# A change to a kernel

A Trainium2 kernel in Tile. Each change is traced through the code before it is run; then its result is given, and at the end why.

## The inputs

From the reference program:

~~~python
D_MODEL = 1024
BATCH = 1
SEQ = 256
DEPTH = 1
RET_HEADS = 4
RET_DV = D_MODEL // RET_HEADS
RET_DK = RET_DV // 2
RET_CHUNK = 128
SC_WIDTH = D_MODEL
CONV_WIDTH = 3
NSA_DH = 64
NSA_HEADS = D_MODEL // NSA_DH
NSA_KV_HEADS = 4
NSA_HPG = NSA_HEADS // NSA_KV_HEADS
CMP_BLOCK = 32
CMP_STRIDE = 16
CMP_HIDDEN = 256
SLC_BLOCK = 64
N_SELECT = 16
WINDOW = 512
Q_CHUNK = 64
D_FF = ((8 * D_MODEL // 3 + 127) // 128) * 128
N_BRANCH = 3
EPS = 1e-6
NEG = -1e30
FORCE = 1e6
RET_QK_W = RET_HEADS * RET_DK
RET_V_W = RET_HEADS * RET_DV
NSA_Q_W = NSA_HEADS * NSA_DH
NSA_KV_W = NSA_KV_HEADS * NSA_DH
IN_SPLITS = (RET_QK_W, RET_QK_W, RET_V_W, RET_V_W, SC_WIDTH, SC_WIDTH, SC_WIDTH,
             NSA_Q_W, 6 * NSA_KV_W, 3 * NSA_HEADS, N_BRANCH * D_MODEL)
IN_WIDTH = sum(IN_SPLITS)
IN_OFFSETS = tuple(np.cumsum(IN_SPLITS)[:-1].tolist())
kernel_name = 'hybrid_retention_shortconv_nsa_block'
_drawn_inputs = setup_inputs
def setup_inputs(seed: int = 0) -> dict:
    key = jax.random.key(seed)
    ks = jax.random.split(key, 17)
    nrm = jax.random.normal
    f32 = jnp.float32
    return {
        'x': nrm(ks[0], (BATCH, SEQ, D_MODEL), f32),
        'attn_norm_w': 1.0 + 0.02 * nrm(ks[1], (DEPTH, D_MODEL), f32),
        'w_in': nrm(ks[2], (DEPTH, D_MODEL, IN_WIDTH), f32) * D_MODEL ** -0.5,
        'ret_norm_w': 1.0 + 0.02 * nrm(ks[3], (DEPTH, RET_V_W), f32),
        'w_ret_out': nrm(ks[4], (DEPTH, RET_V_W, D_MODEL), f32) * RET_V_W ** -0.5,
        'sc_conv_w': nrm(ks[5], (DEPTH, CONV_WIDTH, SC_WIDTH), f32) * CONV_WIDTH ** -0.5,
        'w_sc_out': nrm(ks[6], (DEPTH, SC_WIDTH, D_MODEL), f32) * SC_WIDTH ** -0.5,
        'nsa_cmp_pos': 0.02 * nrm(ks[7], (DEPTH, 2, CMP_BLOCK, NSA_DH), f32),
        'nsa_cmp_w1': nrm(ks[8], (DEPTH, 2, CMP_BLOCK * NSA_DH, CMP_HIDDEN), f32) * (CMP_BLOCK * NSA_DH) ** -0.5,
        'nsa_cmp_w2': nrm(ks[9], (DEPTH, 2, CMP_HIDDEN, NSA_DH), f32) * CMP_HIDDEN ** -0.5,
        'w_nsa_out': nrm(ks[10], (DEPTH, NSA_Q_W, D_MODEL), f32) * NSA_Q_W ** -0.5,
        'w_mix_out': nrm(ks[11], (DEPTH, D_MODEL, D_MODEL), f32) * D_MODEL ** -0.5,
        'ffn_norm_w': 1.0 + 0.02 * nrm(ks[12], (DEPTH, D_MODEL), f32),
        'w_ffn_up': nrm(ks[13], (DEPTH, D_MODEL, 2 * D_FF), f32) * D_MODEL ** -0.5,
        'ffn_conv_w': nrm(ks[14], (DEPTH, CONV_WIDTH, 2 * D_FF), f32) * CONV_WIDTH ** -0.5,
        'w_ffn_down': nrm(ks[15], (DEPTH, D_FF, D_MODEL), f32) * D_FF ** -0.5,
        'final_norm_w': 1.0 + 0.02 * nrm(ks[16], (D_MODEL,), f32),
    }
def setup_inputs(seed=0):
    import zlib
    import numpy as np
    out = dict(_drawn_inputs(seed))
    spreads = {}
    factors = {'ret_norm_w': 8.0, 'nsa_cmp_pos': 39.574, 'ffn_norm_w': 4.457, 'final_norm_w': 8.161}
    for name, (base, spread) in spreads.items():
        noise = np.random.default_rng([zlib.crc32(name.encode()), seed]).standard_normal(out[name].shape)
        drawn = base * np.exp(spread * noise) if base else spread * noise
        out[name] = __import__('jax').numpy.asarray(drawn.astype(out[name].dtype))
    for name, factor in factors.items():
        out[name] = (out[name] * factor).astype(out[name].dtype)
    return out
~~~

## The kernel

This version passes the check below. Parts that the changes do not touch are left out, as marked.

~~~python
import math
from contextlib import ExitStack
import numpy as np
import concourse.bass as bass
import concourse.tile as tile
from concourse import mybir
from concourse._compat import with_exitstack
from concourse.masks import make_identity
F32 = mybir.dt.float32
F32R = mybir.dt.float32r
AF = mybir.ActivationFunctionType
OP = mybir.AluOpType
AX = mybir.AxisListType
PSUM = bass.MemoryType.PSUM
S = 256
D = 1024
KB = 8
NEG = -1e30
BIG = 3.0e38
EPS = 1e-6
NF = 22
RQ, RK, RV, RG = 0, 512, 1024, 2048
SB, SC, SX, NQ = 3072, 4096, 5120, 6144
KC, VC, KS, VS, KW, VW = 7168, 7424, 7680, 7936, 8192, 8448
NG, MG = 8704, 8752
CV_ATT, CV_RET, CV_FFN, CV_SC, CV_FC, CV_POS, CV_W2K, CV_W2V = 0, 8, 16, 24, 48, 180, 212, 468
CV_N = 596
# ... lines 28 to 57 left out
):
    nc = tc.nc
    V, A, T, G = nc.vector, nc.scalar, nc.tensor, nc.gpsimd
    def f32(ap):
        return ap.bitcast(F32)
    def pool(name, **kw):
        return tc.tile_pool(name=name, bufs=1, reuse_waits="tile", **kw)
    keep = ctx.enter_context(pool("keep"))
    wpool = ctx.enter_context(pool("wpool"))
    psum = ctx.enter_context(tc.tile_pool(name="psum", bufs=1, space=PSUM))
    mix_es = ctx.enter_context(ExitStack())
    def bank(tag):
        t = psum.tile([128, 512], F32, tag=tag, name=f"ps_{tag}", bufs=3 if tag == "mm" else 5)
        return t
    ident = keep.tile([128, 128], F32, name="ident")
    cvt = keep.tile([128, CV_N], F32, name="cvt")
    cmt = keep.tile([128, CM_N], F32, name="cmt")
# ... lines 75 to 81 stand in the diff
            self.raw, self.parts = [], []
        def load(self):
            for ap, n in self.srcs:
                r = wpool.tile([128, 1024], F32, tag="raw", name="raw", bufs=RAWB)
                nc.sync.dma_start(r[:, :n], ap)
# ... lines 87 to 96 stand in the diff
    def halves(name, i):
        w = wp[_INDEX[(name, i)]]
        return [(w[:, 0:1024], 1024), (w[:, 1024:2048], 1024)]
    def then(it, f, before=False):
        old = it.consume
        def go(parts):
            if before:
                f()
            old(parts)
            if not before:
                f()
        it.consume = go
        return it
    def piece(name, i, consume, **kw):
        return Item(halves(name, i), consume, **kw)
    def mm(o, l, r, start, stop):
        T.matmul(o, l, r, start=start, stop=stop, skip_group_check=True)
    def mm3(o, l, r, start, stop):
        (lh, ll), (rh, rl) = l, r
        mm(o, lh, rh, start, False)
        mm(o, lh, rl, False, False)
        mm(o, ll, rh, False, stop)
    pending = []
    def later(f):
        pending.append(f)
    def stream(items, gen=None, la=2, ls=1):
        n = len(items)
        for i in range(-la, n):
            if 0 <= i + la < n and not items[i + la].raw:
                items[i + la].load()
            if 0 <= i + ls < n and not items[i + ls].parts:
                items[i + ls].split()
            if i < 0:
                continue
            due = pending[:]
            pending.clear()
            items[i].consume(items[i].parts)
            for f in due:
                f()
# ... lines 136 to 150 stand in the diff
        ah, al = act
        st = {}
        def go(half):
            def run(parts):
                for t in range(2):
                    if half == 0:
                        st[t] = bank("mm")
                    for q, (hi, lo) in enumerate(parts):
                        for kk in range(2):
                            k = half * 4 + q * 2 + kk
                            c = slice(kk * 512, (kk + 1) * 512)
                            a = slice(t * 128, (t + 1) * 128)
                            mm3(st[t], (ah[:, k, a], al[:, k, a]), (hi[:, c], lo[:, c]), k == 0, k == KB - 1)
                    if half == 1:
                        evac(t, st[t])
            return run
# ... lines 167 to 173 stand in the diff
    xw = [yp.tile([128, KB, S], F32R, tag=n, name=n) for n in ("ynsah", "ynsal")]
    sq = yp.tile([128, KB, S], F32, tag="yscl", name="sq")
    attn_w = yp.tile([128, KB], F32, name="attn_w")
    nc.scalar.dma_start(attn_w, cv[:, CV_ATT : CV_ATT + KB])
    V.memset(mhalf, -0.5)
    warm = yp.tile([128, 2], F32, name="warm")
    A.activation(warm, mhalf, AF.Exp)
    V.memset(ones, 1.0)
    make_identity(nc, ident)
    def attw(k):
        return attn_w[:, k : k + 1]
    def head_load(c):
        nc.sync.dma_start(xT_s[:, 2 * c : 2 * c + 2, :], xT[:, 2 * c : 2 * c + 2, :])
    def head_chunk(c):
        for k in range(2 * c, 2 * c + 2):
            A.activation(xw[0][:, k, :], xT_s[:, k, :], AF.Copy, scale=attw(k))
            V.scalar_tensor_tensor(
                xw[1][:, k, :], xT_s[:, k, :], attw(k), f32(xw[0][:, k, :]), op0=OP.mult, op1=OP.subtract
            )
# ... lines 193 to 213 stand in the diff
            if k % 2 == 1:
                c = slice(k - 1, k + 1)
                A.copy(hT[0][:, c, :], xT_s[:, c, :])
                V.tensor_sub(hT[1][:, c, :], xT_s[:, c, :], f32(hT[0][:, c, :]))
    att_es = ExitStack()
    at = att_es.enter_context(pool("at"))
    kd = [at.tile([128, 4, 528], F32R, name=n) for n in ("kdh", "kdl")]
    vz = at.tile([128, 2, 2, 4, 128], F32R, name="vz")
    vbd = at.tile([128, 4, 4, 128], F32R, name="vbd")
    sg = at.tile([128, 2, 48], F32, name="sg")
    KCOL = {("ks", 1): 0, ("ks", 0): 128, ("kw", 0): 272, ("kw", 1): 400}
# ... lines 225 to 231 stand in the diff
            p4 = ps.rearrange("p (b t) -> p b t", b=2)
# ... lines 233 to 239 stand in the diff
            pos = cvt[:, CV_POS + 16 * kv : CV_POS + 16 * kv + 16]
            A.copy(bb[:, :, 0, 0, 15], pos)
            V.tensor_sub(bb[:, :, 1, 0, 15], pos, f32(bb[:, :, 0, 0, 15]))
            d5 = d.rearrange("p g (c l two) -> p l g c two", two=2, l=8)
            for i in range(2):
                src = d5[:, :, :, i : i + 15, 0]
                hi, lo = (bb[:, 8 * i : 8 * i + 8, x, :, 0:15] for x in range(2))
                A.copy(hi, src)
                V.tensor_sub(lo, src, f32(hi))
            blk[kv] = bb.rearrange("p l s g c -> p l (s g c)")
        return evac
    def key_evac(name):
        def evac(ps):
            p4 = ps.rearrange("p (b t) -> p b t", b=2)
            for par in range(2):
                r = slice(par * 64, par * 64 + 64)
                o = slice(64 - par * 64, 128 - par * 64)
                kv4 = [k.rearrange("p (b two) t -> p b two t", two=2) for k in kd]
                for t in range(2):
                    c = KCOL[(name, t)]
                    src = p4[r, :, t * 128 : (t + 1) * 128]
                    dst = [k[r, :, par, c : c + 128] for k in kv4]
                    A.copy(dst[0], src)
                    V.tensor_sub(dst[1], src, f32(dst[0]))
                c = min(KCOL[(name, t)] for t in range(2))
                for k in kv4:
                    nc.gpsimd.dma_start(k[o, :, par, c : c + 256], k[r, :, par, c : c + 256])
        return evac
    hid = {}
    def w1_consume(kv, half):
        def go(parts):
            if half == 0:
                hid[kv] = bank("aux")
            ps = hid[kv][:, 0:256]
            for q, (hi, lo) in enumerate(parts):
                for l in range(4):
                    lp = half * 8 + q * 4 + l
                    c = slice(l * 256, (l + 1) * 256)
                    mm(ps, blk[kv][:, lp, :], hi[:, c], lp == 0, False)
                    mm(ps, blk[kv][:, lp, :], lo[:, c], False, lp == 15)
            if half == 1:
                compress_act(kv, ps)
# ... lines 282 to 293 left out
        V.tensor_scalar(s1, s1, 0.044715, 1.0, op0=OP.mult, op1=OP.add)
        V.tensor_mul(s1, s1, z)
        A.activation(s1, s1, AF.Tanh, scale=a)
        V.scalar_tensor_tensor(s1, s1, 1.0, z, op0=OP.add, op1=OP.mult)
        later(lambda: compress_out(kv, s1))
    def compress_out(kv, th):
        pt = bank("aux")
# ... lines 301 to 333 left out
    def vv_evac(t, br, ps):
        rs = rs0[:, t : t + 1]
        pv = ps[:, 0:256].rearrange("p (g d) -> p g d", g=4)
        hi, lo = vz[:, t, br, :, 0:64], vz[:, t, br, :, 64:128]
        A.activation(hi, pv, AF.Copy, scale=rs)
        V.scalar_tensor_tensor(lo, pv, rs, f32(hi), op0=OP.mult, op1=OP.subtract)
    def vv_items():
        st = {}
        def go(ks, off):
            def run(parts):
# ... lines 344 to 346 left out
                for k in ks:
                    hi, lo = parts[k - off]
# ... lines 349 to 370 left out
        for ks in ([0], [1], [2, 3], [4, 5], [6, 7]):
# ... lines 372 to 376 left out
    def q_evac(g):
        def evac(ps):
            p4 = ps.rearrange("p (b t) -> p b t", b=2)
            qs = at.tile([128, 2, 2, S], F32R, tag="qs", name="qs", bufs=2)
            for par in range(2):
                r = slice(par * 64, par * 64 + 64)
                o = slice((1 - par) * 64, (1 - par) * 64 + 64)
                A.mul(qs[r, par], p4[r], 0.125)
                V.scalar_tensor_tensor(qs[o, par], p4[r], 0.125, f32(qs[r, par]), op0=OP.mult, op1=OP.subtract)
            qs_t[g] = qs
        return evac
    def soft_step(u, t, pr):
        g, par = u["g"], u["par"]
# ... lines 390 to 416 left out
        for r, src, c, n, mk in regs:
            V.tensor_tensor_reduce(
                p[:, c : c + n], src, cmt[:, mk : mk + n], -1.0, BIG, OP.add, OP.min, st[:, r : r + 1]
            )
        for r, src, c, n, mk in regs:
            pp = p[:, c : c + n]
            A.activation(pp, pp, AF.Exp, bias=st[:, r : r + 1], scale=-1.0, accum_out=sm[:, r : r + 1])
        V.reciprocal(sm, sm)
        V.tensor_mul(sm, sm, gv[:, t, g, par, pr, :])
        for r, src, c, n, mk in regs:
            pp, cf = p[:, c : c + n], sm[:, r : r + 1]
# ... lines 428 to 434 stand in the diff
                V.tensor_scalar(pp, pp, cf, None, op0=OP.mult)
    JOBS = [
        [(0, pr, t, (0 if t == 0 else 128), pr * 256 + t * 128) for pr in range(2) for t in range(2)],
        [(1, pr, t, (144 if t == 0 else 272), pr * 256 + t * 128) for pr in range(2) for t in range(2)],
        [(br, pr, 1, (0 if br == 0 else 400), br * 256 + pr * 128) for br in range(2) for pr in range(2)],
    ]
    def pt_step(u, j):
# ... lines 442 to 449 stand in the diff
    def av_step(u, j):
        g = u["g"]
        ph, pl = u.pop(j)
        if j == 0:
            u["og"] = bank("aux")
        og = u["og"]
        if j < 2:
            mm(og, vz[:, 0, j, g, :], ph, j == 0, False)
            mm(og, vz[:, 0, j, g, :], pl, False, False)
        else:
            o = og.rearrange("p (b t) -> p b t", b=2)[:, :, 128:256]
            for br in range(2):
                c = slice(br * 256, br * 256 + 256)
                for x in (ph, pl):
                    mm(o, vz[:, 1, br, g, :], x[:, c].rearrange("p (b t) -> p b t", b=2), False, False)
    def pc_step(u):
        if u["pcT"] is None:
            return
        pt = bank("aux")
# ... lines 469 to 473 left out
    def out_step(u):
        g, par, og = u["g"], u["par"], u["og"]
# ... lines 476 to 516 left out
        A.activation(o, z, AF.Copy, scale=w[2])
        V.scalar_tensor_tensor(o[:, 1:S], z[:, 0 : S - 1], w[1], o[:, 1:S], op0=OP.mult, op1=OP.add)
        V.scalar_tensor_tensor(o[:, 2:S], z[:, 0 : S - 2], w[0], o[:, 2:S], op0=OP.mult, op1=OP.add)
    def scx_evac(j):
        def evac(ps):
            sx = sc_tmp.tile([128, S], F32, tag="sx", name="sx", bufs=1)
            A.copy(sx, ps[:, S : 2 * S])
            V.tensor_mul(sx, ps[:, 0:S], sx)
            u = sc_tmp.tile([128, S], F32, tag="u", name="u", bufs=3)
            conv3(sx, [cvt[:, CV_SC + 8 * i + j : CV_SC + 8 * i + j + 1] for i in range(3)], u)
            sc_prod[j] = u
        return evac
    def sb_evac(i):
        def evac(ps):
            for b in range(2):
                j = 2 * i + b
                u = sc_prod[j]
                V.tensor_mul(u, ps[:, b * S : (b + 1) * S], u)
                A.copy(ysc[0][:, j, :], u)
                V.tensor_sub(ysc[1][:, j, :], u, f32(ysc[0][:, j, :]))
        return evac
    rsh = at.tile([128, 2], F32, name="rsh")
    def scx(j, **kw):
        return piece("scx", j, f_consume(hT, scx_evac(j)), **kw)
    def sbp(j, **kw):
        return piece("sb", j, f_consume(hT, sb_evac(j)), **kw)
    def nqp(g, **kw):
        return piece("nq", g, f_consume(hT, q_evac(g)), **kw)
    def head_rest():
        head_rstd()
# ... lines 547 to 554 stand in the diff
        piece("w1", 1, w1_consume(0, 1)),
        nqp(0),
        piece("w1", 2, w1_consume(1, 0)),
        scx(0),
        piece("w1", 3, w1_consume(1, 1)),
# ... lines 560 to 566 stand in the diff
    vv[1].load()
    head_load(2)
    head_load(3)
    nc.sync.dma_start(cvt, cv)
    nc.sync.dma_start(cmt, cm)
    head_chunk(0)
    vv[0].split()
    head_chunk(1)
    vv[1].split()
# ... lines 576 to 579 left out
    V.tensor_scalar(rethalf, cvt[:, CV_RET : CV_RET + 8], 0.5, None, op0=OP.mult)
    stream(items)
    ynsa = [yp.tile([128, KB, S], F32R, tag=n, name=n) for n in ("ynsah", "ynsal")]
    ysc = [yp.tile([128, KB, S], F32R, tag=n, name=n) for n in ("ysch", "yscl")]
    stream([sbp(0), scx(2)])
    assert not pending
    splitters.pop()
    cp_es.close()
# ... lines 588 to 625 stand in the diff
    aw_es.close()
# ... lines 627 to 633 stand in the diff
    rct = rp.tile([128, 1536], F32, name="rct")
    nc.scalar.dma_start(rct, rc)
# ... lines 636 to 667 stand in the diff
            A.copy(hi, ps)
            V.tensor_sub(lo, ps, f32(hi))
        return evac
    def rg_evac(c):
        def evac(t, ps):
            g = gg[(t, c)]
            A.activation(g, ps, AF.Tanh, scale=0.5)
            V.scalar_tensor_tensor(g, g, 1.0, ps, op0=OP.add, op1=OP.mult)
        return evac
    def ret_scores(u):
        h = u["h"]
        (qh, ql), (kh, kl) = [[z[:, h, :] for z in qk[n]] for n in ("q", "k")]
        ps = bank("aux")
        for kt in range(2):
            ks = slice(kt * 128, (kt + 1) * 128)
# ... lines 683 to 694 left out
    def ret_values(u):
# ... lines 696 to 706 left out
        rs = rp.tile([128, 2], F32, tag="rs2", name="rs2", bufs=2)
# ... lines 708 to 711 left out
        G.tensor_tensor(rs, rs, mhalf, op=OP.pow)
# ... lines 713 to 718 left out
    def ret_out(u):
        h = u["h"]
        pt = bank("aux")
        for t in range(2):
            gt = gg[(t, h // 2)][:, (h % 2) * 256 : (h % 2) * 256 + 256]
            for b in range(2):
                T.transpose(pt[:, b * 256 + t * 128 : b * 256 + t * 128 + 128], gt[:, b * 128 : b * 128 + 128], ident)
        for b in range(2):
            kk = 2 * h + b
            src = pt[:, b * 256 : b * 256 + 256]
            w = rethalf[:, kk : kk + 1]
            A.activation(yret[0][:, kk, :], src, AF.Copy, scale=w)
            V.scalar_tensor_tensor(yret[1][:, kk, :], src, w, f32(yret[0][:, kk, :]), op0=OP.mult, op1=OP.subtract)
    def retention():
        us = [{"h": h} for h in range(4)]
        for i in range(6):
            if i < 4:
                ret_scores(us[i])
            if 1 <= i < 5:
                ret_values(us[i - 1])
# ... lines 739 to 752 stand in the diff
        pass
# ... lines 754 to 767 stand in the diff
        A.activation(hn[t][:, cc], x2[t][:, cc], AF.Square, accum_out=q[:, 0:1])
        if c == 0:
            V.tensor_scalar(q[:, 1:2], q[:, 0:1], 1.0 / D, EPS, op0=OP.mult, op1=OP.add)
            ssq[t] = q
        else:
            V.scalar_tensor_tensor(q[:, 1:2], q[:, 0:1], 1.0 / D, ssq[t][:, 1:2], op0=OP.mult, op1=OP.add)
# ... lines 774 to 841 stand in the diff
                    ps[:, b * S : (b + 1) * S],
                    [cvt[:, CV_FC + 44 * i + ch : CV_FC + 44 * i + ch + 1] for i in range(3)],
                    u[:, b, :],
                )
            A.activation(u[:, 0, :], u[:, 0, :], AF.Silu)
            V.tensor_mul(u[:, 0, :], u[:, 0, :], u[:, 1, :])
            hi, lo = (z[:, j % 2, :] for z in acts[j // 2])
            A.copy(hi, u[:, 0, :])
            V.tensor_sub(lo, u[:, 0, :], f32(hi))
        return evac
    pd = {}
    def dn_consume(i):
        def go(parts):
            ah, al = acts[i]
            last = i == NF // 2 - 1
            for t in range(2):
                a = slice(t * 128, (t + 1) * 128)
                for c in range(2):
# ... lines 860 to 870 left out
                    if last:
                        V.tensor_add(x2[t][:, w], pd[(t, c)], x2[t][:, w])
                        half_stat(t, c)
                        V.tensor_mul(x2[t][:, w], x2[t][:, w], finb[:, w])
# ... lines 875 to 877 left out
        return go
    def finish(t):
        rs = ssq[t]
        c0, c1 = slice(0, 512), slice(512, 1024)
        A.activation(hn[t][:, c0], x2[t][:, c0], AF.Copy, scale=rs)
# ... lines 883 to 891 stand in the diff
    stream(items)
    b_es.close()
def _consts():
    p = np.arange(128)
    cm = np.zeros((128, CM_N), np.float32)
    cm[:, CM_T : CM_T + 128] = np.where(p[None, :] <= p[:, None], 0.0, NEG)
    c = np.arange(16)
    for t, o in ((0, CM_C0), (1, CM_C1)):
        tok = p[:, None] + 128 * t
        cm[:, o : o + 16] = np.where((16 * c[None, :] + 31 <= tok) & (c[None, :] < 15), 0.0, NEG)
    cm[:, CM_ANY] = p >= 31
    h = (p // 16) % 4
    for q in range(4):
        cm[:, CM_BLK + q] = h == q
    j = np.arange(64)
# ... lines 907 to 917 stand in the diff
        rc[:, 512 + 256 * hh : 512 + 256 * (hh + 1)] = np.where(rel >= 0, np.exp(lg * np.maximum(rel, 0)), 0.0) * 128.0**-0.5
    return cm, rc
def _pack(w):
    w_in = w["w_in"][0]
    def fm(src, *cols):
        b = np.stack([src[:, c : c + 128].reshape(KB, 128, 128) for c in cols])
        return b.transpose(2, 0, 1, 3).reshape(128, 2048)
# ... lines 925 to 931 stand in the diff
    wp = np.empty((len(_ORDER), 128, 2048), np.float32)
# ... lines 933 to 950 stand in the diff
            a = dn[256 * i : 256 * i + 256].reshape(2, 128, D).transpose(1, 0, 2).reshape(128, 2048)
        wp[n] = a
    wv = np.concatenate([w_in[:, VS : VS + 256], w_in[:, NG : NG + 48], w_in[:, VW : VW + 256]], 1)
    wv = wv.reshape(KB, 128, 560).transpose(1, 0, 2)
    def pk(v):
        return v.reshape(-1, 128).T
    pos = w["nsa_cmp_pos"][0].reshape(2, 16, 2, 64).transpose(2, 3, 0, 1).reshape(128, 32)
    w2 = w["nsa_cmp_w2"][0].reshape(2, 2, 128, 64)
    w2k = np.concatenate([w2[0], w2[0]], -1).transpose(1, 0, 2).reshape(128, 256)
    w2v = w2[1].transpose(1, 0, 2).reshape(128, 128)
    cv = np.concatenate(
# ... lines 962 to 974 left out
    xT = x.T.reshape(KB, 128, S).transpose(1, 0, 2)
    xt = x.reshape(2, 128, D).transpose(1, 0, 2)
    cm, rc = _consts()
    return {"xT": xT, "xt": xt, "wp": wp, "wv": wv, "cv": cv, "fin": w["final_norm_w"].reshape(1, D), "cm": cm, "rc": rc}
def kernel(**inputs):
# ... lines 980 to 985 left out
    for name, a in _pack({k: np.asarray(v) for k, v in inputs.items()}).items():
        a = np.ascontiguousarray(a)
        arrays[f"in_{name}_dram"] = a
        args.append(nc.dram_tensor(f"in_{name}_dram", a.shape, _mybir.dt.from_np(a.dtype), kind="ExternalInput").ap())
    args.append(nc.dram_tensor("out_0_dram", (128, 2, D), F32, kind="ExternalOutput").ap())
# ... lines 991 to 995 left out
~~~

## The check

Each version is built for the chip and then run in the instruction-level simulator with its race detector on. The run must end, and the outputs must be finite and agree with the reference within bounds. A version can fail by a data race, a semaphore race, a deadlock, NaN or inf, wrong values, a read of memory that it has not written, or a refusal by the build. The simulator fills memory that was never written with NaN and refuses most reads of bytes that still belong to an earlier tile. Tile gives a tile its slot at its first write; tiles of one tag take their slots in the order in which the code first writes them, while other ready work may be reordered; a deadlock over slots is found when the kernel is built.

## Change 1, to the kernel above

~~~diff
--- before.py
+++ after.py
@@ -75,7 +75,11 @@
     mhalf = keep.tile([128, 2], F32, name="mhalf")
     rethalf = keep.tile([128, 8], F32, name="rethalf")
     RAWB, SPB = 4, 5
-    splitters, count = [(wpool, SPB)] * SPB, [0]
+    def ring(p, nb):
+        def get():
+            return [p.tile([128, 1024], F32R, tag=n, name=n, bufs=nb) for n in ("whi", "wlo")]
+        return [get] * nb
+    splitters, count = ring(wpool, SPB), [0]
     class Item:
         def __init__(self, srcs, consume, pull=0):
             self.srcs, self.consume, self.pull = srcs, consume, pull
@@ -87,10 +91,8 @@
                 self.raw.append(r)
         def split(self):
             for (ap, n), r in zip(self.srcs, self.raw):
-                wq, nb = splitters[count[0] % len(splitters)]
+                hi, lo = splitters[count[0] % len(splitters)]()
                 count[0] += 1
-                hi = wq.tile([128, 1024], F32R, tag="whi", name="whi", bufs=nb)
-                lo = wq.tile([128, 1024], F32R, tag="wlo", name="wlo", bufs=nb)
                 A.copy(hi[:, :n], r[:, :n])
                 V.tensor_sub(lo[:, :n], r[:, :n], f32(hi[:, :n]))
                 self.parts.append((hi, lo))
@@ -136,15 +138,17 @@
             for _ in range(items[i].pull):
                 if gen is not None:
                     next(gen, None)
-    def f_consume(act, evac):
-        ah, al = act
+    def f_consume(act, evac, kmajor=False):
         def go(parts):
+            ah, al = act() if callable(act) else act
             ps = bank("mm")
-            for b, (hi, lo) in enumerate(parts):
+            order = [(b, k) for k in range(KB) for b in range(2)] if kmajor else [(b, k) for b in range(2) for k in range(KB)]
+            for n, (b, k) in enumerate(order):
+                hi, lo = parts[b]
+                c = slice(k * 128, (k + 1) * 128)
                 o = ps[:, b * 256 : (b + 1) * 256]
-                for k in range(KB):
-                    c = slice(k * 128, (k + 1) * 128)
-                    mm3(o, (hi[:, c], lo[:, c]), (ah[:, k, :], al[:, k, :]), k == 0, k == KB - 1)
+                start = n == 0 if kmajor else k == 0
+                mm3(o, (hi[:, c], lo[:, c]), (ah[:, k, :], al[:, k, :]), start, k == KB - 1)
             evac(ps)
         return go
     def t_pair(name, i0, act, evac, **kw):
@@ -167,7 +171,7 @@
         return [piece(name, i0, go(0), **kw), piece(name, i0 + 1, go(1), **kw)]
     yp = mix_es.enter_context(pool("yp"))
     hT = [yp.tile([128, KB, S], F32R, tag=n, name=n) for n in ("hTh", "hTl")]
-    m = [yp.tile([128, D], F32, name=f"m{t}") for t in range(2)]
+    M = []
     rstd = yp.tile([128, S], F32, name="rstd")
     ones = yp.tile([128, 128], F32, name="ones")
     xT_s = yp.tile([128, KB, S], F32, tag="ysch", name="xT_s")
@@ -193,21 +197,24 @@
     def head_square(c):
         cs = slice(2 * c, 2 * c + 2)
         A.activation(sq[:, cs, :], xT_s[:, cs, :], AF.Square)
+    def row_rstd(ps, rs):
+        V.tensor_scalar(rs, ps, 1.0 / D, EPS, op0=OP.mult, op1=OP.add)
+        G.tensor_tensor(rs, rs, mhalf, op=OP.pow)
+    def spread(rs, tmp, dst):
+        pb = bank("aux")
+        for t in range(2):
+            c = slice(t * 128, (t + 1) * 128)
+            V.tensor_scalar(tmp[:, c], ident, rs[:, t : t + 1], None, op0=OP.mult)
+            mm(pb[:, c], ones, tmp[:, c], True, True)
+        V.tensor_copy(dst, pb[:, 0:S])
     rs0 = yp.tile([128, 2], F32, name="rs0")
     def head_rstd():
         ps = bank("aux")
         for t in range(2):
             for k in range(KB):
                 mm(ps[:, t : t + 1], sq[:, k, t * 128 : (t + 1) * 128], ones[:, 0:1], k == 0, k == KB - 1)
-        rs = rs0
-        V.tensor_scalar(rs, ps[:, 0:2], 1.0 / D, EPS, op0=OP.mult, op1=OP.add)
-        G.tensor_tensor(rs, rs, mhalf, op=OP.pow)
-        pb = bank("aux")
-        for t in range(2):
-            c = slice(t * 128, (t + 1) * 128)
-            V.tensor_scalar(sq[:, 1, c], ident, rs[:, t : t + 1], None, op0=OP.mult)
-            mm(pb[:, c], ones, sq[:, 1, c], True, True)
-        V.tensor_copy(rstd, pb[:, 0:S])
+        row_rstd(ps[:, 0:2], rs0)
+        spread(rs0, sq[:, 1, :], rstd)
     def head_h():
         for k in range(KB):
             V.scalar_tensor_tensor(xT_s[:, k, :], xT_s[:, k, :], attw(k), rstd, op0=OP.mult, op1=OP.mult)
@@ -225,7 +232,7 @@
     sc_tmp = att_es.enter_context(pool("sc_tmp"))
     cp_es = ExitStack()
     cp = cp_es.enter_context(pool("cp"))
-    splitters += [(cp, 1)]
+    splitters += [lambda: (lambda z: (z[:, 0, :], z[:, 1, :]))(yp.tile([128, 2, 1024], F32R, tag="m", name="w_m"))]
     blk = {}
     def cmp_raw_evac(kv):
         def evac(ps):
@@ -233,7 +240,8 @@
             d = cp.tile([128, 4, S], F32, tag="dd", name="dd", bufs=2)
             dv = d.rearrange("p (b two) t -> p b two t", two=2)
             for par in range(2):
-                A.copy(dv[0:64, :, par, :], p4[par * 64 : par * 64 + 64])
+                r = slice(par * 64, par * 64 + 64)
+                V.tensor_tensor(dv[0:64, :, par, :], p4[r], rstd[r].unsqueeze(1).to_broadcast([64, 2, S]), op=OP.mult)
             nc.scalar.dma_start(d[64:128, :, 0 : S - 1], d[0:64, :, 1:S])
             bb = cp.tile([128, 16, 2, 4, 16], F32R, tag="bb", name="bb", bufs=2)
             G.memset(f32(bb), 0.0)
@@ -428,7 +436,7 @@
             if r == 0:
                 h = par + 2 * pr
                 o = u["pc"][:, t].rearrange("p (s h c) -> p s h c", s=2, h=4)[:, :, h, :]
-                V.tensor_scalar(o, pp.unsqueeze(1).to_broadcast([128, 2, 16]), cf, None, op0=OP.mult)
+                A.activation(o, pp.unsqueeze(1).to_broadcast([128, 2, 16]), AF.Copy, scale=cf)
             elif r == 1:
                 A.activation(pp, pp, AF.Copy, scale=cf)
             else:
@@ -442,8 +450,8 @@
         pt = bank("aux")
         for br, pr, t, c, dst in JOBS[j]:
             T.transpose(pt[:, dst : dst + 128], u["P"][(t, pr)][:, c : c + 128], ident)
-        ph = aw.tile([128, 512], F32R, tag="ph", name="ph", bufs=3)
-        pl = aw.tile([128, 512], F32R, tag="pl", name="pl", bufs=3)
+        ph = aw.tile([128, 512], F32R, tag="ph", name="ph", bufs=2)
+        pl = aw.tile([128, 512], F32R, tag="pl", name="pl", bufs=2)
         A.copy(ph, pt)
         V.tensor_sub(pl, pt, f32(ph))
         u[j] = (ph, pl)
@@ -547,8 +555,8 @@
         V.tensor_scalar(rsh, rs0, 0.5, None, op0=OP.mult)
     vv = vv_items()
     items = vv + [
-        piece("kc", 0, f_consume(hT, cmp_raw_evac(0))),
-        piece("vc", 0, f_consume(hT, cmp_raw_evac(1))),
+        piece("kc", 0, f_consume(xw, cmp_raw_evac(0))),
+        then(piece("vc", 0, f_consume(xw, cmp_raw_evac(1))), head_h, before=True),
         piece("ks", 0, f_consume(hT, key_evac("ks"))),
         piece("w1", 0, w1_consume(0, 0)),
         piece("kw", 0, f_consume(hT, key_evac("kw"))),
@@ -560,7 +568,6 @@
         scx(1),
     ]
     then(vv[1], head_rest)
-    then(vv[2], head_h)
     head_load(0)
     vv[0].load()
     head_load(1)
@@ -588,38 +595,44 @@
     aw = aw_es.enter_context(pool("aw"))
     thg = {}
     def mg_evac(key):
-        def evac(t, ps):
-            th = yp.tile([128, 512], F32, tag="thg", name="thg", bufs=4)
+        def evac(ps):
+            th = yp.tile([128, 512], F32, tag="thg", name="thg", bufs=6)
             A.activation(th, ps, AF.Tanh, scale=0.5)
-            thg[(key, t)] = th
-        return evac
-    def o_evac(key, first):
-        c = slice(key[1] * 512, key[1] * 512 + 512)
-        def evac(t, ps):
-            th = thg[(key, t)]
-            d = m[t][:, c]
-            if first:
+            thg[key] = th
+        return evac
+    def o_evac(key):
+        n, j = key
+        def evac(ps):
+            th = thg[key]
+            if not M:
+                M.append(yp.tile([128, KB, S], F32, tag="m", name="m"))
+            d = M[0][:, 2 * j : 2 * j + 2, :].rearrange("p b t -> p (b t)")
+            if n == "o_sc":
                 V.scalar_tensor_tensor(d, th, 1.0, ps, op0=OP.add, op1=OP.mult)
-            else:
-                V.scalar_tensor_tensor(th, th, 1.0, ps, op0=OP.add, op1=OP.mult)
-                V.tensor_add(d, d, th)
+                return
+            V.scalar_tensor_tensor(th, th, 1.0, ps, op0=OP.add, op1=OP.mult)
+            V.tensor_add(d, d, th)
+            if n == "o_ret":
+                hi, lo = (z[:, 2 * j : 2 * j + 2, :].rearrange("p b t -> p (b t)") for z in mT)
+                A.mul(hi, d, 0.5)
+                V.scalar_tensor_tensor(lo, d, 0.5, f32(hi), op0=OP.mult, op1=OP.subtract)
         return evac
     GATE = {"o_ret": 0, "o_sc": 1, "o_nsa": 2}
     YY = {"o_sc": ysc, "o_nsa": ynsa}
-    def mg_items(n, c, **kw):
-        return t_pair("mg", (GATE[n] * 2 + c) * 2, hT, mg_evac((n, c)), **kw)
-    def o_items(n, c, first=False, **kw):
-        return t_pair(n, c * 2, YY[n], o_evac((n, c), first), **kw)
+    def mgp(n, j, **kw):
+        return piece("mg", GATE[n] * 4 + j, f_consume(hT, mg_evac((n, j))), **kw)
+    def op(n, j, **kw):
+        return piece(n, j, f_consume(YY[n], o_evac((n, j))), **kw)
     att = attention()
     items = []
-    plan = [("q", 1, 2), ("x", 3, 2), ("b", 1, 2), ("x", 4, 1), ("x", 5, 2), ("q", 2, 2)]
-    plan += [("b", 2, 2), ("x", 6, 2), ("x", 7, 2), ("q", 3, 2), ("b", 3, 2)]
+    plan = [("q", 1, 2), ("x", 3, 2), ("b", 1, 1), ("x", 4, 2), ("x", 5, 1), ("q", 2, 2)]
+    plan += [("b", 2, 1), ("x", 6, 2), ("x", 7, 1), ("q", 3, 2), ("b", 3, 1)]
     for kind, i, p in plan:
         items.append({"x": scx, "b": sbp, "q": nqp}[kind](i, pull=p))
-    for c in range(2):
-        items += mg_items("o_sc", c, pull=2)
-    for c in range(2):
-        items += o_items("o_sc", c, True, pull=2)
+    for j in range(4):
+        items += [mgp("o_sc", j, pull=2), op("o_sc", j, pull=1)]
+    for j in range(4):
+        items += [mgp("o_nsa", j, pull=2)]
     stream(items, att)
     for _ in att:
         pass
@@ -627,7 +640,7 @@
     att_es.close()
     b_es = ExitStack()
     bp = b_es.enter_context(pool("bp"))
-    yret = [bp.tile([128, KB, S], F32R, name=n) for n in ("yreth", "yretl")]
+    yret = [bp.tile([128, KB, S], F32R, tag=n, name=n) for n in ("yreth", "yretl")]
     YY["o_ret"] = yret
     r_es = ExitStack()
     rp = r_es.enter_context(pool("rp"))
@@ -636,32 +649,22 @@
     qk = {n: [rp.tile([128, 4, S], F32R, name=f"{n}{x}") for x in "hl"] for n in ("q", "k")}
     rv = [rp.tile([128, 2, D], F32R, name=f"rv{x}") for x in "hl"]
     gg = {(t, c): rp.tile([128, 512], F32, name=f"gg{t}{c}") for t in range(2) for c in range(2)}
-    def rope_evac(n):
-        def evac(t, ps):
-            p4 = ps.rearrange("p (h a d) -> p h a d", h=4, a=2)
-            C = rct[:, t * 128 : (t + 1) * 128].rearrange("p (o e) -> p o e", o=1).to_broadcast([128, 4, 128])
-            s3 = rct[:, 256 + t * 128 : 256 + (t + 1) * 128].rearrange("p (o e) -> p o e", o=1)
-            t1 = rp.tile([128, 4, 128], F32, tag="t1", name="t1", bufs=2)
-            t2 = rp.tile([128, 4, 2, 64], F32, tag="t2", name="t2", bufs=1)
-            V.tensor_tensor(t1, ps.rearrange("p (h e) -> p h e", h=4), C, op=OP.mult)
+    def rope_evac(n, i):
+        def evac(ps):
+            p3 = ps.rearrange("p (h t) -> p h t", h=2)
+            C = rct[:, 0:S].unsqueeze(1)
+            Sn = rct[:, S : 2 * S].unsqueeze(1)
+            t1 = rp.tile([128, 2, S], F32, tag="t1", name="t1", bufs=2)
+            t2 = rp.tile([128, 2, S], F32, tag="t2", name="t2", bufs=1)
+            V.tensor_tensor(t1, p3, C.to_broadcast([128, 2, S]), op=OP.mult)
             for a in range(2):
-                V.tensor_tensor(
-                    t2[:, :, a, :],
-                    p4[:, :, 1 - a, :],
-                    s3[:, :, a * 64 : a * 64 + 64].to_broadcast([128, 4, 64]),
-                    op=OP.mult,
-                )
-            V.tensor_tensor(t1, t1, t2.rearrange("p h a d -> p h (a d)"), op=OP.add)
-            later(lambda: rope_out(n, t, t1))
-        return evac
-    def rope_out(n, t, t1):
-        pt = bank("aux")
-        for h in range(4):
-            T.transpose(pt[:, h * 128 : (h + 1) * 128], t1[:, h, :], ident)
-        pt3 = pt.rearrange("p (h t) -> p h t", h=4)
-        hi, lo = (z[:, :, t * 128 : (t + 1) * 128] for z in qk[n])
-        A.copy(hi, pt3)
-        V.tensor_sub(lo, pt3, f32(hi))
+                o, r = slice(64 * a, 64 * a + 64), slice(64 - 64 * a, 128 - 64 * a)
+                V.tensor_tensor(t2[o], p3[r], Sn[o].to_broadcast([64, 2, S]), op=OP.mult)
+            V.tensor_add(t1, t1, t2)
+            hi, lo = (z[:, 2 * i : 2 * i + 2, :] for z in qk[n])
+            A.copy(hi, t1)
+            V.tensor_sub(lo, t1, f32(hi))
+        return evac
     def rv_evac(c):
         def evac(t, ps):
             hi, lo = (z[:, t, c * 512 : (c + 1) * 512] for z in rv)
@@ -739,14 +742,14 @@
             if i >= 2:
                 ret_out(us[i - 2])
             yield
-    items = t_pair("rq", 0, hT, rope_evac("q")) + t_pair("rk", 0, hT, rope_evac("k"))
+    items = [piece("r" + n, i, f_consume(hT, rope_evac(n, i))) for n in "qk" for i in range(2)]
     for c in range(2):
         items += t_pair("rv", 2 * c, hT, rv_evac(c))
     items += t_pair("rg", 0, hT, rg_evac(0))
     p1 = dict(pull=1)
     items += t_pair("rg", 2, hT, rg_evac(1), **p1)
-    items += mg_items("o_nsa", 0, **p1) + o_items("o_nsa", 0, **p1)
-    items += mg_items("o_nsa", 1) + o_items("o_nsa", 1)
+    for j in range(4):
+        items += [op("o_nsa", j, **p1)]
     ret = retention()
     stream(items, ret)
     for _ in ret:
@@ -754,14 +757,13 @@
     r_es.close()
     mp = b_es.enter_context(pool("mp"))
     wpool2 = b_es.enter_context(pool("wpool2"))
-    splitters += [(wpool2, 3)] * 3
+    splitters += ring(wpool2, 3)
     mT = [yp.tile([128, KB, S], F32R, tag=n, name="mT") for n in ("ysch", "yscl")]
-    x2b = yp.tile([128, 2, D], F32, tag="ynsah", name="x2b")
-    hnb = yp.tile([128, 2, D], F32, tag="ynsal", name="hnb")
-    x2, hn = ([z[:, t, :] for t in range(2)] for z in (x2b, hnb))
-    for t in range(2):
-        nc.scalar.dma_start(x2[t], xt[:, t, :])
-    ssq = {}
+    x2T = mp.tile([128, KB, S], F32, name="x2T")
+    nc.scalar.dma_start(x2T, xT)
+    x2w = [yp.tile([128, KB, S], F32R, tag=n, name="x2w") for n in ("ynsah", "ynsal")]
+    ps_q = []
+    sq2 = []
     def half_stat(t, c):
         cc = slice(c * 512, c * 512 + 512)
         q = mp.tile([128, 2], F32, tag=f"ssq{c}", name="ssq", bufs=2)
@@ -774,68 +776,81 @@
             rs = mp.tile([128, 1], F32, tag="rs", name="rs", bufs=2)
             G.tensor_tensor(rs, q[:, 1:2], mhalf[:, 0:1], op=OP.pow)
             ssq[t] = rs
-    def m_transpose(c):
-        for t in range(2):
-            pt = bank("aux")
-            for b in range(4):
-                T.transpose(pt[:, b * 128 : (b + 1) * 128], m[t][:, c * 512 + b * 128 : c * 512 + (b + 1) * 128], ident)
-            p3 = pt.rearrange("p (b t) -> p b t", b=4)
-            hi, lo = (z[:, 4 * c : 4 * c + 4, t * 128 : (t + 1) * 128] for z in mT)
-            A.mul(hi, p3, 0.5)
-            V.scalar_tensor_tensor(lo, p3, 0.5, f32(hi), op0=OP.mult, op1=OP.subtract)
-    pm = {}
-    def mix_lo(c):
-        def go(parts):
+    ssq = {}
+    def ffw(k):
+        return cvt[:, CV_FFN + k : CV_FFN + k + 1]
+    def mix_evac(j):
+        def evac(ps):
+            if j == 0:
+                ps_q.append(bank("aux"))
+                sq2.append(yp.tile([128, KB, S], F32, tag="m", name="sq2"))
+            for k in (2 * j, 2 * j + 1):
+                c = slice((k % 2) * S, (k % 2) * S + S)
+                V.tensor_add(x2T[:, k, :], ps[:, c], x2T[:, k, :])
+                A.activation(x2w[0][:, k, :], x2T[:, k, :], AF.Copy, scale=ffw(k))
+                V.scalar_tensor_tensor(x2w[1][:, k, :], x2T[:, k, :], ffw(k), f32(x2w[0][:, k, :]), op0=OP.mult, op1=OP.subtract)
+            ks = slice(2 * j, 2 * j + 2)
+            A.activation(sq2[0][:, ks, :], x2T[:, ks, :], AF.Square)
+            if j < 3:
+                later(lambda: mix_sums(j))
+        return evac
+    def mix_sums(j):
+        for k in (2 * j, 2 * j + 1):
             for t in range(2):
-                pm[(t, c)] = bank("aux")
-                mix_mm(t, c, parts, 0)
-        return go
-    def mix_mm(t, c, parts, half):
-        a = slice(t * 128, (t + 1) * 128)
-        for q, (hi, lo) in enumerate(parts):
-            for kk in range(2):
-                k = half * 4 + q * 2 + kk
-                w = slice(kk * 512, (kk + 1) * 512)
-                mm3(pm[(t, c)], (mT[0][:, k, a], mT[1][:, k, a]), (hi[:, w], lo[:, w]), k == 0, k == 7)
-    def mix_hi(parts):
+                mm(
+                    ps_q[0][:, t : t + 1],
+                    sq2[0][:, k, t * 128 : (t + 1) * 128],
+                    ones[:, 0:1],
+                    k == 0 and t == 0,
+                    k == KB - 1,
+                )
+        if j == 3:
+            row_rstd(ps_q[0][:, 0:2], rs0)
+            spread(rs0, sq2[0][:, 0, :], rstd)
+    items = []
+    for j in range(4):
+        items += [mgp("o_ret", j), op("o_ret", j)]
+    items += [piece("mix", j, f_consume(mT, mix_evac(j), kmajor=j == 0)) for j in range(4)]
+    fp = b_es.enter_context(pool("fp"))
+    h2 = []
+    finb = fp.tile([128, D], F32, name="finb")
+    nc.scalar.dma_start(finb, fin.to_broadcast([128, D]))
+    x2, hn = [], []
+    NX = 2
+    def ffn_h():
+        h2.extend(yp.tile([128, KB, S], F32R, tag=n, name="h2") for n in ("hTh", "hTl"))
+        for c in range(4):
+            hf = fp.tile([128, 2, S], F32, tag="hf", name="hf", bufs=1)
+            ks = slice(2 * c, 2 * c + 2)
+            for b in range(2):
+                k = 2 * c + b
+                V.scalar_tensor_tensor(hf[:, b, :], x2T[:, k, :], ffw(k), rstd, op0=OP.mult, op1=OP.mult)
+            A.copy(h2[0][:, ks, :], hf)
+            V.tensor_sub(h2[1][:, ks, :], hf, f32(h2[0][:, ks, :]))
+    def token_major():
+        x2b = bp.tile([128, 2, D], F32, tag="yreth", name="x2b")
+        hnb = bp.tile([128, 2, D], F32, tag="yretl", name="hnb")
+        x2.extend(x2b[:, t, :] for t in range(2))
+        hn.extend(hnb[:, t, :] for t in range(2))
         for t in range(2):
             for c in range(2):
-                mix_mm(t, c, parts[2 * c : 2 * c + 2], 1)
-                cc = slice(c * 512, c * 512 + 512)
-                V.tensor_add(x2[t][:, cc], pm[(t, c)], x2[t][:, cc])
-                half_stat(t, c)
-    items = []
-    for c in range(2):
-        items += mg_items("o_ret", c) + o_items("o_ret", c)
-        then(items[-1], lambda c=c: later(lambda: m_transpose(c)))
-    items += [piece("mix", 0, mix_lo(0)), piece("mix", 2, mix_lo(1))]
-    items += [Item(halves("mix", 1) + halves("mix", 3), mix_hi)]
-    stream(items)
-    fp = b_es.enter_context(pool("fp"))
-    h2 = [yp.tile([128, KB, S], F32R, tag=n, name="h2") for n in ("hTh", "hTl")]
-    finb = fp.tile([128, D], F32, name="finb")
-    nc.scalar.dma_start(finb, fin.to_broadcast([128, D]))
-    for t in range(2):
-        rs = ssq[t]
-        A.activation(hn[t][:, 0:512], x2[t][:, 0:512], AF.Copy, scale=rs)
-        V.tensor_scalar(hn[t][:, 512:1024], x2[t][:, 512:1024], rs, None, op0=OP.mult)
-        for c in range(2):
-            pt = bank("aux")
-            for b in range(4):
-                T.transpose(pt[:, b * 128 : (b + 1) * 128], hn[t][:, (4 * c + b) * 128 : (4 * c + b + 1) * 128], ident)
-            for b in range(4):
-                kk = 4 * c + b
-                w = cvt[:, CV_FFN + kk : CV_FFN + kk + 1]
-                src = pt[:, b * 128 : (b + 1) * 128]
-                hi, lo = (z[:, kk, t * 128 : (t + 1) * 128] for z in h2)
-                A.activation(hi, src, AF.Copy, scale=w)
-                V.scalar_tensor_tensor(lo, src, w, f32(hi), op0=OP.mult, op1=OP.subtract)
+                pt = bank("mm")
+                for b in range(4):
+                    T.transpose(pt[:, b * 128 : (b + 1) * 128], x2T[:, 4 * c + b, t * 128 : (t + 1) * 128], ident)
+                A.copy(x2[t][:, c * 512 : (c + 1) * 512], pt)
     acts = {}
     def up_evac(j):
         def evac(ps):
+            if j == 0:
+                mix_sums(3)
             if j % 2 == 0:
                 acts[j // 2] = [fp.tile([128, 2, S], F32R, tag=f"act{x}", name=f"act{x}", bufs=3) for x in "hl"]
             u = fp.tile([128, 2, S], F32, tag="uu", name="uu", bufs=3)
+            if j < NX:
+                z = fp.tile([128, 2, S], F32, tag="zz", name="zz", bufs=1)
+                zf = z.rearrange("p b t -> p (b t)")
+                V.tensor_tensor(z, ps.rearrange("p (b t) -> p b t", b=2), rstd.unsqueeze(1).to_broadcast([128, 2, S]), op=OP.mult)
+                ps = zf
             for b in range(2):
                 ch = j + NF * b
                 conv3(
@@ -883,9 +898,14 @@
         nc.sync.dma_start(out[:, t, c0], hn[t][:, c0])
         V.tensor_scalar(hn[t][:, c1], x2[t][:, c1], rs, None, op0=OP.mult)
         nc.scalar.dma_start(out[:, t, c1], hn[t][:, c1])
-    items = []
     for j in range(NF):
-        items.append(piece("up", j, f_consume(h2, up_evac(j))))
+        act = x2w if j < NX else lambda: h2
+        it = piece("up", j, f_consume(act, up_evac(j), kmajor=j == 0))
+        if j == 1:
+            then(it, ffn_h, before=True)
+        if j == NF - 4:
+            then(it, token_major)
+        items.append(it)
         if j % 2 == 1 and j >= 3:
             items.append(piece("dn", j // 2 - 1, dn_consume(j // 2 - 1)))
     items.append(piece("dn", NF // 2 - 1, dn_consume(NF // 2 - 1)))
@@ -907,11 +927,10 @@
     cm[:, CM_SEL : CM_SEL + 64] = (p[:, None] % 64 == j[None, :]) * 1.0 + (p[:, None] % 64 == 15) * 1.0
     rc = np.zeros((128, 1536), np.float32)
     theta = 10000.0 ** (-np.linspace(0.0, 1.0, 64, dtype=np.float32))
-    for t in range(2):
-        ang = ((p + 128 * t).astype(np.float32)[:, None] * theta[None, :].astype(np.float32)).astype(np.float32)
-        co, si = np.cos(ang), np.sin(ang)
-        rc[:, t * 128 : (t + 1) * 128] = np.concatenate([co, co], 1)
-        rc[:, 256 + t * 128 : 256 + (t + 1) * 128] = np.concatenate([-si, si], 1)
+    pos = np.arange(S).astype(np.float32)
+    ang = (pos[None, :] * np.tile(theta, 2).astype(np.float32)[:, None]).astype(np.float32)
+    rc[:, 0:S] = np.cos(ang)
+    rc[:, S : 2 * S] = np.where(p[:, None] < 64, -1.0, 1.0) * np.sin(ang)
     for hh in range(4):
         lg = np.log1p(-(2.0 ** (-5.0 - hh)))
         rel = np.arange(256)[None, :] - p[:, None]
@@ -925,7 +944,8 @@
     def tm(src, col, half):
         return src[half * 512 : half * 512 + 512, col : col + 512].reshape(4, 128, 512).transpose(1, 0, 2).reshape(128, 2048)
     single = {"kc": KC, "vc": VC, "ks": KS, "kw": KW}
-    tcol = {"rq": RQ, "rk": RK, "rv": RV, "rg": RG, "mg": MG}
+    tcol = {"rv": RV, "rg": RG}
+    fcol = {"rq": RQ, "rk": RK, "nq": NQ, "sb": SB, "mg": MG}
     outs = {"o_sc": "w_sc_out", "o_nsa": "w_nsa_out", "o_ret": "w_ret_out", "mix": "w_mix_out"}
     w1 = w["nsa_cmp_w1"][0].reshape(2, 2, 8, 128, 256)
     up, dn = w["w_ffn_up"][0], w["w_ffn_down"][0]
@@ -933,18 +953,16 @@
     for n, (name, i) in enumerate(_ORDER):
         if name in single:
             a = fm(w_in, single[name], single[name] + 128)
-        elif name == "nq":
-            a = fm(w_in, NQ + 256 * i, NQ + 256 * i + 128)
+        elif name in fcol:
+            a = fm(w_in, fcol[name] + 256 * i, fcol[name] + 256 * i + 128)
         elif name == "scx":
             a = fm(w_in, SC + 128 * i, SX + 128 * i)
-        elif name == "sb":
-            a = fm(w_in, SB + 256 * i, SB + 256 * i + 128)
         elif name == "w1":
             a = w1[i // 2, i % 2].transpose(1, 0, 2).reshape(128, 2048)
         elif name in tcol:
             a = tm(w_in, tcol[name] + 512 * (i // 2), i % 2)
         elif name in outs:
-            a = tm(w[outs[name]][0], 512 * (i // 2), i % 2)
+            a = fm(w[outs[name]][0], 256 * i, 256 * i + 128)
         elif name == "up":
             a = fm(up, 128 * i, NF * 128 + 128 * i)
         else:
~~~

### Trace

1. Hunks in order.
- `ring`/`split`: the (hi, lo) tiles come from closures.
- `f_consume`: callable `act`, and a `kmajor` order with one start per "mm" bank.
- `m` is removed and `M` added, tag "m" in `yp`. `row_rstd` and `spread` are factored out.
- The sixth splitter moves from `cp` to `yp` tag "m". `cmp_raw_evac` multiplies by `rstd`.
- `pc` scaling moves to ScalarE. `ph`/`pl` go from 3 to 2 buffers.
- `kc`/`vc` read `xw`, and `head_h` runs before `vc`.
- Gates and outputs become feature-major, `thg` has 6 slots, and pulls change.
- `yret` gets tags. Rope becomes feature-major. `o_nsa` gates are computed earlier.
- Mix is feature-major: `x2T`, `x2w`, `ps_q`, `sq2`, `h2`, `token_major`, and `up` 0 and 1 scaled by `rstd` afterwards.
- `_consts` and `_pack` change layout.

2. Splitters. Does `ring` alter slot order? The list is still five getters on `wpool` plus one, and later three on `wpool2`, chosen by `count[0] % len(splitters)`. The sixth returns `z[:, 0, :]` and `z[:, 1, :]` of an 8192-byte tile in tag "m", one slot. Ordinary pieces split two sources, so its uses are six splits, or three items, apart. With `ls=1` the earlier consumer is already emitted. `splitters.pop()` follows `stream([sbp(0), scx(2)])`, which consumes everything it split, so `M` can then take the slot.

3. `kmajor`. The order is (b0,k0), (b1,k0), (b0,k1) and so on. Start is set only at n=0. Can the b=1 half, columns 256–511, add onto old data? The Trainium skill's PSUM page says a starting matmul clears the bits of the whole 2 KiB bank over the written quadrants, and a matmul without the flag overwrites where the bit is clear. M is 128, so all quadrants are covered. The first b=1 matmul overwrites and the next two of `mm3` add. Clean. In the other order, b=1's start at k=0 clears bits only after b=0 has finished.

4. Head. `xw` = x·attn_w, written by `head_chunk`. `kc` and `vc` now use it, then multiply by `rstd` per token column. Is `rstd` ready? `then(vv[1], head_rest)` runs `head_rstd`, three items before `kc`. `head_h` fills `hT` before `vc`, and `ks` is the first printed `hT` reader after it. `ynsa`, which shares tags with `xw`, is made only after this stream. `ysc` likewise follows the last `xT_s` access.

5. `cmp_raw_evac` operands: `p4[r]` in PSUM, `rstd[r]` in SBUF on the same partitions, output on 0–63. There is one PSUM input and one SBUF input, so the two-SBUF-input rule is not engaged.

6. Attention. `ph`/`pl` with two slots: can three `pt_step` calls come before the first `av_step`? Three outstanding would close a cycle only if the first `av_step` depended on the third. The generator's loop is left out, so this stays a risk. Pulls: before `q2` they drop from 9 to 8, before `q3` from 17 to 14, so a `qs_t[g]` is never needed earlier than before. Could `q3`'s evacuation wait on the `qs` slot of g=1? It may, but the readers of g=1 use "aux" banks and do not depend on it. Total pulls are 21+16=37 before and 17+12+8=37 after.

7. `pc`: the ScalarE Copy has a [128,1] scale and a zero-step source [128,2,16], with output slice [128,2,16]. Shapes match.

8. Gates. `mgp` index is GATE·4+j, at most 11. The old index (GATE·2+c)·2+1 also reached 11. Columns MG+256i cover GATE·1024+256j. The `thg` slots: `o_sc` holds one at a time, `o_nsa` holds four, and the first `o_ret` gate makes at most five, against six. `M` slice 2j..2j+1 flattens to 512 columns, matching `ps` as (b t). `o_sc` writes all four slices before `o_nsa` and `o_ret` add. `mT` is bound before the `o_ret` items run, and its slots were `ysc`'s, last read by `o_sc`.

9. Rope. For a=0: output partitions 0–63, `p3` on 64–127, `Sn` on 0–63 with the −sin sign. For a=1: output 64–127 from `p3` 0–63 with +sin. That equals the old [-si, si] pair. Is `p3[r]` with `Sn[o]` illegal, since their quadrants differ? The Vector page compares the start partitions of SBUF inputs, and `p3` is PSUM. `V.tensor_add(t1, t1, t2)` starts both inputs at 0. `rc[:, 0:S]` is cos(t·theta[p%64]). Piece i holds heads 2i and 2i+1, as `qk[n][:, 2*i : 2*i+2]` expects.

10. Mix. Piece j yields features 2j and 2j+1; `x2T` has the layout of `xT`. `ps_q`: the start at k=0, t=0 clears the bank, column 1 overwrites next, and the rest accumulate. `mix_sums(0)` runs after mix 1, `mix_sums(2)` after mix 3, and `mix_sums(3)` inside `up_evac(0)` before `rstd` is read there. `sq2` takes tag "m" after the last `M` reader, in the `o_ret` j=3 evacuation. `spread` reuses `sq2[:, 0, :]` after the sums have read it, an ordering Tile tracks.

11. FFN. `up` 0 and 1 use `x2w` and scale by `rstd` before the token convolution, which is necessary and is done (`ps = zf`). `ffn_h` runs before item 1, filling `h2` in all eight k slices; item 2 resolves `lambda: h2` at run time. The `hT` tags are free because its last reader is the `o_ret` gate j=3.

12. `token_major` runs after `up` 18. It uses "mm" banks, so the `pd` banks are not disturbed. It writes all four (t, c) parts of `x2` before the last `dn` reads them. `x2b` and `hnb` reuse the `yret` tags, last read by `o_ret`. `half_stat` writes `hn` before `finish` overwrites and outputs it.

13. Space in the last phase, bytes: keep without `cmt` 2960; wpool 57344; yp 71264 (six 8192 tags, "m" 8192, `thg` 12288, `rstd` 1024, `ones` 512, small 96); bp 16384; mp 8384; wpool2 24576; fp 26624. The sum is 207536 against about 212,800, leaving about 5,300, or about 1,300 columns, for `cmt`. `CM_N` is left out; the printed masks are 128+16+16+1+4+64 wide. In attention the `yp` growth of 4096 equals the `ph`/`pl` saving. Retention grows by 4096 and its remaining tiles are left out, so that total cannot be formed.

14. Packing. `fcol` gives fm(256i, 256i+128) for rq, rk, nq, sb and mg; `outs` does the same. The `rv`, `rg` and `dn` paths keep their layouts. Piece counts match the old keys.

15. Weighing. No printed line gives a fault. The riskiest new access is the second half of a `kmajor` bank and column 1 of `ps_q`, both started by another region's flag; the whole-bank clear closes it. What remains open is the unseen attention order with two `ph` slots, and space in retention. The forecast is a pass.

Verdict before the run: it passes the check (chance of passing: 80 in 100).

### Result

The version passed the check.

## Why change 1 passed

A near version was refused by the build:

~~~text
ValueError: Not enough space for pool "cp" with 36 kb per partition, max_allocated=0 in MemoryType.SB. There was 32.53125 kb per partition left
  Pool allocated at kernel.py:232
  line 1006, in kernel: kernel_body(tc, *args)
~~~

From that version to this one:

~~~diff
--- before.py
+++ after.py
@@ -76,5 +76,9 @@
     rethalf = keep.tile([128, 8], F32, name="rethalf")
     RAWB, SPB = 4, 5
-    splitters, count = [(wpool, SPB)] * SPB, [0]
+    def ring(p, nb):
+        def get():
+            return [p.tile([128, 1024], F32R, tag=n, name=n, bufs=nb) for n in ("whi", "wlo")]
+        return [get] * nb
+    splitters, count = ring(wpool, SPB), [0]
     class Item:
         def __init__(self, srcs, consume, pull=0):
@@ -88,8 +92,6 @@
         def split(self):
             for (ap, n), r in zip(self.srcs, self.raw):
-                wq, nb = splitters[count[0] % len(splitters)]
+                hi, lo = splitters[count[0] % len(splitters)]()
                 count[0] += 1
-                hi = wq.tile([128, 1024], F32R, tag="whi", name="whi", bufs=nb)
-                lo = wq.tile([128, 1024], F32R, tag="wlo", name="wlo", bufs=nb)
                 A.copy(hi[:, :n], r[:, :n])
                 V.tensor_sub(lo[:, :n], r[:, :n], f32(hi[:, :n]))
@@ -170,5 +172,5 @@
     yp = mix_es.enter_context(pool("yp"))
     hT = [yp.tile([128, KB, S], F32R, tag=n, name=n) for n in ("hTh", "hTl")]
-    m = yp.tile([128, KB, S], F32, tag="m", name="m")
+    M = []
     rstd = yp.tile([128, S], F32, name="rstd")
     ones = yp.tile([128, 128], F32, name="ones")
@@ -231,5 +233,5 @@
     cp_es = ExitStack()
     cp = cp_es.enter_context(pool("cp"))
-    splitters += [(cp, 1)]
+    splitters += [lambda: (lambda z: (z[:, 0, :], z[:, 1, :]))(yp.tile([128, 2, 1024], F32R, tag="m", name="w_m"))]
     blk = {}
     def cmp_raw_evac(kv):
@@ -603,5 +605,7 @@
         def evac(ps):
             th = thg[key]
-            d = m[:, 2 * j : 2 * j + 2, :].rearrange("p b t -> p (b t)")
+            if not M:
+                M.append(yp.tile([128, KB, S], F32, tag="m", name="m"))
+            d = M[0][:, 2 * j : 2 * j + 2, :].rearrange("p b t -> p (b t)")
             if n == "o_sc":
                 V.scalar_tensor_tensor(d, th, 1.0, ps, op0=OP.add, op1=OP.mult)
@@ -754,5 +758,5 @@
     mp = b_es.enter_context(pool("mp"))
     wpool2 = b_es.enter_context(pool("wpool2"))
-    splitters += [(wpool2, 3)] * 3
+    splitters += ring(wpool2, 3)
     mT = [yp.tile([128, KB, S], F32R, tag=n, name="mT") for n in ("ysch", "yscl")]
     x2T = mp.tile([128, KB, S], F32, name="x2T")
~~~

The place that did not fit is the head phase, while `cp` is open beside `yp`. The change raises `thg` from 4 to 6 slots of 2048 bytes, so `yp` grows by 4096 bytes. The near version still kept `splitters += [(cp, 1)]`, which put `whi` and `wlo`, 8 KiB, in `cp`. The build wanted 36 kb with 32.53125 kb left, 3.46875 short. Taking back the 4 KiB gives 36.53125, so the growth likely used up the passing kernel's slack.

The line that keeps it right is the `yp.tile([128, 2, 1024], F32R, tag="m", name="w_m")` getter. It drops 8 KiB from `cp`, leaving 28 kb, and borrows a slot that the feature-major sum needs only later.

Sharing is safe by the code: `splitters.pop()` comes after `stream([sbp(0), scx(2)])` has consumed every split part, and `M.append(...)` first runs in an `o_sc` evacuation. An eager `m` is replaced by `M = []`, and `sq2` takes the tag after the last `o_ret` read. The rule, that open pools must fit the partition together, comes from the message.

On a chip. No chip run of this version is shown, and a pass in the simulator leaves that open.

The trace in hindsight. The forecast was right. Step 2 decided the sharing of tag "m", but no step added up the `cp` phase, where the near version failed; step 13 sums only the last phase. Step 4 says `head_rest` runs "three items before `kc`": the loop lists five `vv` groups, so `kc` is four after `vv[1]`. Step 13's "keep without `cmt` 2960" pads the small tiles to 32 bytes but not `cvt`; 2384 pads to 2400, so 2976, a sum of 207552 and about 5,300 left. Step 6's doubt on two `ph` slots rests on the left-out generator, and step 13's retention total on left-out tiles. The pass settles both for the build.

To carry over. When a change adds slots to a long-lived pool, sum every phase that opens a pool beside it, and check that a borrowed tag's earlier user has been fully consumed before the later tile is written.
